# A change to a kernel

A Trainium2 kernel in raw Bass. Each change is traced through the code before it is run; then its result is given, and at the end why.

## The inputs

From the reference program:

~~~python
D_MODEL = 1024
BATCH = 1
SEQ = 1024
DEPTH = 1
DEC_BATCH = 8
DEC_SEQ = 4
PAST_LEN = 1024
PAGE_SIZE = 128
MLA_HEADS = 8
MLA_NOPE = 64
MLA_ROPE = 32
MLA_V = 64
MLA_Q_LORA = 256
MLA_KV_LORA = 128
MLA_SCALE = (MLA_NOPE + MLA_ROPE) ** -0.5
Q_BLOCK = 128
RET_HEADS = 4
RET_DK = 128
RET_DV = 128
RET_CHUNK = 128
N_EXPERTS = 64
N_GROUPS = 8
TOPK_GROUPS = 4
TOP_K = 6
EXPERT_FF = 256
SHARED_FF = 256
ROUTED_SCALE = 2.5
MOE_BLOCK = 128
ROPE_BASE = 10000.0
LN_EPS = 1e-5
RMS_EPS = 1e-6
DEEPNORM_ALPHA = (2 * DEPTH) ** 0.25
DEEPNORM_BETA = (8 * DEPTH) ** -0.25
IN_SPLITS = (MLA_Q_LORA, MLA_KV_LORA, MLA_ROPE, RET_HEADS * RET_DK, RET_HEADS * RET_DK,
             RET_HEADS * RET_DV, RET_HEADS * RET_DV, D_MODEL, D_MODEL)
IN_WIDTH = sum(IN_SPLITS)
kernel_name = 'hybrid_mla_retention_moe_deepnorm_step'
~~~

The reference program's inputs, by name, type and shape:

~~~text
x_prompt: float32 [1, 1024, 1024]
x_sample: float32 [8, 4, 1024]
cache_ckv: float32 [80, 128, 128]
cache_krope: float32 [80, 128, 32]
state_ret: float32 [8, 4, 128, 128]
page_table: int32 [8, 8]
w_in: float32 [1024, 4512]
q_norm_g: float32 [256]
w_q_up: float32 [256, 768]
kv_norm_g: float32 [128]
w_uk: float32 [128, 512]
w_uv: float32 [128, 512]
ret_gn_g: float32 [512]
w_mla_o: float32 [512, 1024]
w_ret_o: float32 [512, 1024]
w_out: float32 [1024, 1024]
ln1_g: float32 [1024]
ln1_b: float32 [1024]
w_router: float32 [1024, 64]
router_bias: float32 [64]
w_exp_gate: float32 [64, 1024, 256]
w_exp_up: float32 [64, 1024, 256]
w_exp_down: float32 [64, 256, 1024]
w_sh_gate: float32 [1024, 256]
w_sh_up: float32 [1024, 256]
w_sh_down: float32 [256, 1024]
ln2_g: float32 [1024]
ln2_b: float32 [1024]
~~~

## The kernel

This version passes the check below. Parts that the changes do not touch are left out, as marked.

~~~python
from contextlib import ExitStack
import concourse.bass as bass
from concourse import mybir
ALU = mybir.AluOpType
ACT = mybir.ActivationFunctionType
F32 = mybir.dt.float32
F32R = mybir.dt.float32r
I32 = mybir.dt.int32
U32 = mybir.dt.uint32
AX = mybir.AxisListType
P = 128
D = 1024
KD = D // P
NT = 9
# ... lines 15 to 19 left out
XT = 1056
TC = XT // 3
QL, KVL, ROPE, NOPE, VD, HEADS = 256, 128, 32, 64, 64, 8
HALF = ROPE // 2
S = 1024
DB, DQ = 8, 4
N_PHYS = 80
PAST = 1024
NE, TOPK, FF = 64, 6, 256
LIST = (NE + 1) * TOK
OVER = 52
BK_STEPS = 34
ALPHA = 2.0 ** 0.25
# ... lines 33 to 36 left out
NS = DB * DQ
# ... lines 38 to 42 left out
def project(nc, passed, x_hi, x_lo, gw_sb, gw_in, gates, rot, rot_in, a_rot, ident, id_in, a_ident, xT, w_in, w_gate, proj):
    with ExitStack() as ctx:
# ... lines 45 to 59 left out
        ps = ctx.enter_context(nc.psum_tensor("ps", [P, 4, 512], F32))
# ... lines 61 to 254 left out
def attention(nc, passed, mixT, oT, pages, early, ident, ckv, krp, nxt, a, proj, retT, gateT):
    with ExitStack() as ctx:
        sb = lambda n, s, d=F32: ctx.enter_context(nc.sbuf_tensor("t_" + n, s, d))
        sem = lambda n: nc.alloc_semaphore("t_" + n)
# ... lines 259 to 283 left out
        turned = sb("turned", [P, 16, 512])
        turned_flat = turned[:].rearrange("p a b -> p (a b)")
        cq = turned_flat[:, 0:NT * QL].rearrange("p (t c) -> p t c", t=NT)
        rt = turned_flat[:, NT * (QL + KVL):NT * (QL + KVL) + 4 * TC].rearrange("p (a s c) -> p a s c", a=2, s=2)
# ... lines 288 to 326 left out
        after = lambda m: first[m] + n_groups(m)
# ... lines 328 to 425 left out
        def _(dve):
# ... lines 427 to 439 left out
            for c in range(3):
                at = slice(c * TC, (c + 1) * TC)
                for r in range(2):
# ... lines 443 to 450 left out
                    for j in range(4):
                        part = slice(32 * j, 32 * j + 32)
# ... lines 453 to 526 left out
        def _(act):
# ... lines 528 to 559 left out
            def expo(m):
# ... lines 561 to 569 left out
                for r, h in enumerate(heads):
                    at = slice(512 * r, 512 * r + (i + 1) * P)
                    ins = s_.activation(prob[:, m % 2, at], slot(m, S)[:, at], ACT.Exp, bias=nmax[:, m % 2, r:r + 1], accum_out=sums[:, h, i:i + 1])
# ... lines 573 to 744 left out
def retention(nc, passed, x_hi, x_lo, gw_sb, gw_in, first, rot, rot_in, ident, id_in, ckv, krp, a, proj, retT, gateT, out_ret_p, out_ret_s, out_ckv_p, out_ckv_s, out_kr_p, out_kr_s):
    with ExitStack() as ctx:
# ... lines 747 to 788 left out
        ps = [ctx.enter_context(nc.psum_tensor(f"r_ps{i}", [P, 512], F32)) for i in range(6)] + gate_ps
# ... lines 790 to 803 left out
        def _(sp):
# ... lines 805 to 830 left out
            for h in range(HR):
# ... lines 832 to 850 left out
                if h == 2:
                    sp.wait_ge(ckv_ok, 1)
                    sp.dma_start(out_ckv_p.rearrange("(t p) c -> p t c", p=P), ckv[:, 0:8, :]).then_inc(lat_out, 16)
                    sp.dma_start(out_ckv_s, ckv[0:NS, 8, :]).then_inc(lat_out, 16)
                    sp.wait_ge(kr_ok, 2)
                    sp.dma_start(out_kr_p.rearrange("(t p) c -> p t c", p=P), krp[:, 0:8, NOPE:]).then_inc(lat_out, 16)
                    sp.dma_start(out_kr_s, krp[0:NS, 8, NOPE:]).then_inc(lat_out, 16)
# ... lines 858 to 869 left out
        def _(pool):
# ... lines 871 to 879 left out
            for h in range(HR):
# ... lines 881 to 885 left out
                pool.wait_ge(turned, 6 * h)
# ... lines 887 to 897 left out
                g.tensor_tensor(kds[:], kr[0:NS, 8:9, :].broadcast_to([NS, DB, P]), cols[0:NS, 1:1 + DB].unsqueeze(2).broadcast_to([NS, DB, P]), ALU.mult).then_inc(k_dec, 1)
# ... lines 899 to 904 left out
        def _(dve):
# ... lines 906 to 911 left out
            def rotate(h):
# ... lines 913 to 920 left out
                dve.wait_ge(turned, 6 * h)
# ... lines 922 to 927 left out
            def swish(h):
                for c in range(3):
# ... lines 930 to 932 left out
                    v.tensor_tensor(srg[:, h % 2, at], srg[:, h % 2, at], ps[6 + u % 2][:, 0:TC], ALU.mult).then_inc(srg_ok, 1)
# ... lines 934 to 967 left out
            for h in range(HR):
# ... lines 969 to 985 left out
                v.tensor_tensor(qd_own, qT[:, S:S + NS].rearrange("p (b q) -> p b q", b=DB), qdec[:, S:S + NS].rearrange("p (b q) -> p b q", b=DB), ALU.mult).then_inc(qs_ok, 1)
# ... lines 987 to 990 left out
                v.tensor_tensor(attT_s[:], ps[4][0:NS, 0:NS], dmask_s[:], ALU.mult).then_inc(att_ok, 1)
                dve.wait_ge(state_out, h * 32)
                for n in range(8):
# ... lines 994 to 1001 left out
                    if n == 3:
                        for g in range(2):
                            dve.wait_ge(kv_mm, h * 4 + 2 + g)
                            ins = v.scalar_tensor_tensor(st_out[:, 4 * g:4 * g + 4, :].rearrange("p b n -> p (b n)"), st_in[:, 4 * g:4 * g + 4, :].rearrange("p b n -> p (b n)"), cols[:, 10:11], ps[g][:], ALU.mult, ALU.add)
                        ins.then_inc(sto_ok, 1)
                        split(CH * h + 3)
                split(CH * h + 4)
                for n in range(NT):
# ... lines 1010 to 1017 left out
                    else:
                        dve.wait_ge(os_mm, h + 1)
                        v.bn_stats(bst[0:NS, n, :], ps[4][0:NS, P:2 * P]).then_inc(dv, 1)
# ... lines 1021 to 1031 left out
        def _(act):
            s_ = nc.scalar
            def rounded(n):
                if n < NCH:
                    act.wait_ge(gw_in[n % 2], 16 * (n // 2) + 16)
                    act.wait_ge(g_mm, 3 * max(n - 1, 0))
                    s_.copy(gw_hi[:, n % 2], gw_sb[:, n % 2]).then_inc(gw_rounded, 1)
            def unit(h, u):
# ... lines 1040 to 1043 left out
                if i == 0:
                    if c == 0 and h >= 2:
                        act.wait_ge(r_ev, 3 * (h - 1))
                    s_.activation(srg[:, h % 2, at], bank, ACT.Sigmoid).then_inc(sig_ok, 1)
# ... lines 1048 to 1051 left out
                s_.activation(g_out[:, m % 2, at], bank, ACT.Sigmoid).then_inc(g_ev, 1)
# ... lines 1053 to 1055 left out
            for h in range(HR):
# ... lines 1057 to 1062 left out
                for g in range(6):
                    dst, part = (qT, kT)[g // 3], g % 3
                    w = 512 if part < 2 else P
                    act.wait_ge(turned, h * 6 + g + 1)
                    s_.copy(dst[:, part * 512:part * 512 + w], ps[g % 2][:, 0:w]).then_inc(ev, 1)
# ... lines 1068 to 1090 left out
        def _(pe):
# ... lines 1092 to 1118 left out
            for h in range(HR):
# ... lines 1120 to 1124 left out
                for g in range(6):
                    src, part = (qr, kr)[g // 3], g % 3
# ... lines 1127 to 1136 left out
                    mm.then_inc(turned, 1)
# ... lines 1138 to 1155 left out
                t_.matmul(ps[4][0:NS, 0:NS], kT[:, S:S + NS], qT[:, S:S + NS], start=True, stop=True).then_inc(att_mm, 1)
# ... lines 1157 to 1187 left out
def mixing(nc, passed, mixT, oT, pages, nxt, wo, wo1_in, a, gateT, h_rows, base, tok_list):
    with ExitStack() as ctx:
# ... lines 1190 to 1195 left out
        rT_hi = sb("rT_hi", [P, 4, XT], F32R)
        rT_lo = sb("rT_lo", [P, 4, XT], F32R)
        r_raw, w_raw, sg0, r_in, w_in_s, sg0_in = nxt
        w_hi = sb("w_hi", [P, 2, 8, P], F32R)
        w_lo = sb("w_lo", [P, 2, 8, P], F32R)
        sg = (sg0, sb("sg1", [P, 2, XT]))
        t1 = pages[:, 5632 + 2 * XT:5632 + 2 * XT + 2 * TC].rearrange("p (u n) -> p u n", u=2)
        t2 = pages[:, 4224:4224 + 2 * TC].rearrange("p (u n) -> p u n", u=2)
# ... lines 1204 to 1212 left out
        def _(sp):
# ... lines 1214 to 1222 left out
            sp.dma_start(pages[:, 0:KD * 512].rearrange("p (k n) -> p k n", k=KD), a["w_out"].rearrange("(k p) n -> p k n", p=P)[:, :, 512:D]).then_inc(wo1_in, 16)
            for j in range(2, KD):
                sp.wait_ge(w_hi_ok, 2 * j - 2)
                sp.wait_ge(w_lo_ok, 2 * j - 2)
                sp.dma_start(w_raw[:, j % 2], a["w_mix"][j]).then_inc(w_in_s[j % 2], 16)
# ... lines 1228 to 1231 left out
        def _(pool):
            pool.dma_start(tok_list, a["list_fill"]).then_inc(filled, 16)
            for x in (h_rows, base):
                pool.dma_start(x[XT:TOK, :], a["zero_rows"][0:TOK - XT, :]).then_inc(filled, 16)
# ... lines 1236 to 1238 left out
        def _(act):
            s_ = nc.scalar
            def weights(j, q):
                act.wait_ge(w_in_s[j % 2], 16 * (j // 2) + 16)
                act.wait_ge(b_done, 3 * max(j - 1, 0))
                s_.copy(w_hi[:, j % 2, 4 * q:4 * q + 4], w_raw[:, j % 2, 4 * q:4 * q + 4]).then_inc(w_hi_ok, 1)
            weights(0, 0)
            for k in range(4):
                s_.copy(oT_hi[:, k], oT[:, k]).then_inc(o_hi_ok, 1)
            weights(0, 1)
            act.wait_ge(r_in, 64)
            for k in range(4):
                s_.copy(rT_hi[:, k], r_raw[:, k]).then_inc(r_hi_ok, 1)
# ... lines 1252 to 1256 left out
            for k in range(KD):
                s_.copy(wo_hi[:, k], wo_raw[:, k]).then_inc(wo_hi_ok, 1)
# ... lines 1259 to 1262 left out
        def _(dve):
            v = nc.vector
            def weights(j, q):
                at = slice(4 * q, 4 * q + 4)
# ... lines 1267 to 1271 left out
            def unit(j, c):
                u = 3 * j + c
                at = slice(c * TC, (c + 1) * TC)
# ... lines 1275 to 1278 left out
                v.tensor_tensor(t1[:, u % 2], sg[j % 2][:, 0, at], A[u % 3][:, 0:TC], ALU.mult).then_inc(ta_ok, 1)
                dve.wait_ge(b_done, u + 1)
                v.tensor_tensor(t2[:, u % 2], sg[j % 2][:, 1, at], B[u % 3][:, 0:TC], ALU.mult).then_inc(tb_ok, 1)
# ... lines 1282 to 1308 left out
        def _(pe):
            t_ = nc.tensor
            def part(out, w0, hi, lo, j, c):
                at = slice(c * TC, (c + 1) * TC)
                for k in range(4):
                    for s, (w, x) in enumerate(((w_hi, hi), (w_hi, lo), (w_lo, hi))):
                        mm = t_.matmul(out[:, 0:TC], w[:, j % 2, w0 + k, :], x[:, k, at], start=k == 0 and s == 0, stop=k == 3 and s == 2)
                return mm
            def a_part(j, c):
# ... lines 1318 to 1322 left out
                part(A[u % 3], 0, oT_hi, oT_lo, j, c).then_inc(a_done, 1)
            def b_part(j, c):
# ... lines 1325 to 1329 left out
                part(B[u % 3], 4, rT_hi, rT_lo, j, c).then_inc(b_done, 1)
            def first_part(out, w0, hi, lo, hi_ok, lo_ok, done):
                pe.wait_ge(w_lo_ok, w0 // 4 + 1)
                for k in range(4):
                    pe.wait_ge(hi_ok, k + 1)
                    pe.wait_ge(lo_ok, k + 1)
                    for c in range(3):
                        at = slice(c * TC, (c + 1) * TC)
                        for s, (w, x) in enumerate(((w_hi, hi), (w_hi, lo), (w_lo, hi))):
                            mm = t_.matmul(out[c][:, 0:TC], w[:, 0, w0 + k, :], x[:, k, at], start=k == 0 and s == 0, stop=k == 3 and s == 2)
# ... lines 1340 to 1347 left out
def trunk(nc, passed, begun, mixT, ident, early, wo_parts, m_parts, wb, gu_in, ready, pages, wo1_in, w_d, d_in, a, h_rows, base, tok_list, meta):
    with ExitStack() as ctx:
        sb = lambda n, s, d=F32: ctx.enter_context(nc.sbuf_tensor("m_" + n, s, d))
        sem = lambda n: nc.alloc_semaphore("m_" + n)
        G = 3
        xg, lst, list_u, list_w, g_idx, x_in_e, lists_ok, g_ok, hb_out, z_out = ready
        m_hi, m_lo, z, hb = m_parts
        wo_hi, wo_lo, wo1_hi, wo1_lo = wo_parts
        w_gu = pages[:, 0:KD * 512].rearrange("p (k n) -> p k n", k=KD)
# ... lines 1357 to 1364 stand in the diff
        mhalf = sb("mhalf", [P, 1])
        bias = sb("bias", [P, NE])
        tri = sb("tri", [P, P])
        ones = sb("ones", [P, P])
        iota = sb("iota", [P, NE + 1])
        ebase = sb("ebase", [P, NE])
# ... lines 1371 to 1397 left out
        eqk = sb("eqk", [P, NE])
        bt = sb("bt", [P, 8])
        meta_i = sb("meta_i", [P, 2], I32)
        nblk_i = sb("nblk_i", [P, 1], I32)
        Y, xT, x_turned, xT_act, xT_dve, e_gu_done = begun
        T = ctx.enter_context(nc.psum_tensor("m_T", [P, 2, 512], F32))
# ... lines 1404 to 1413 stand in the diff
        hb_in = [sem(f"hb_in{s}") for s in range(3)]
        block = ctx.enter_context(nc.Block())
        NCONST = 11
        CHOOSE, PLACE = 22, 7
# ... lines 1418 to 1423 stand in the diff
            return slice(t * P, t * P + n_of(t))
        @block.sync
        def _(sp):
            def x_rows(t):
                sp.dma_start(z[0:n_of(t), t % 3, :], a["x"][tok(t), :]).then_inc(x_in_s[t % 3], 16)
            x_rows(0)
# ... lines 1430 to 1436 left out
            sp.dma_start(w_r[:], a["w_router"].rearrange("(k p) n -> p k n", p=P)).then_inc(w_in_s, 16)
            sp.dma_start(w_sd, a["w_sh_down"].rearrange("(k p) n -> p k n", p=P)).then_inc(w_in_s, 16)
            sp.wait_ge(wo1_hi_ok, KD)
            sp.wait_ge(wo1_lo_ok, KD)
            sp.dma_start(w_gu[:, :, 0:256], a["w_sh_gate"].rearrange("(k p) n -> p k n", p=P)).then_inc(w_in_s, 16)
            sp.dma_start(w_gu[:, :, 256:512], a["w_sh_up"].rearrange("(k p) n -> p k n", p=P)).then_inc(w_in_s, 16)
            for t in range(NT):
                sp.wait_ge(h_ok, t + 1)
                sp.dma_start(h_rows[tok(t), :], z[0:n_of(t), t % 3, :]).then_inc(h_out_s[t % 3], 16)
                if t + 3 < NT:
                    sp.wait_ge(turned, 2 * t + 2)
                    sp.wait_ge(h_out_s[t % 3], 16 * (t // 3) + 16)
                    x_rows(t + 3)
            def h_again(t):
                sp.wait_ge(h_out_s[t % 3], 16 * (t // 3) + 16)
                sp.dma_start(hb[0:n_of(t), t % 3, :], h_rows[tok(t), :]).then_inc(hb_in[t % 3], 16)
            for t in range(3):
                h_again(t)
            for n, t in enumerate(ORDER):
                sp.wait_ge(base_ok, n + 1)
                sp.dma_start(base[tok(t), :], again(t)[0:n_of(t), t % 3, :]).then_inc(hb_out[t % 3] if t < 6 else z_out, 16)
# ... lines 1458 to 1461 left out
        def _(pool):
# ... lines 1463 to 1472 left out
            for t in range(NT):
                if t % G == 0:
                    pool.wait_ge(slot_ok, t // G + 1)
                for k in range(TOPK):
                    g.indirect_dma_start(tok_list, bass.IndirectOffsetOnAxis(ap=slot_c[:, t, k:k + 1], axis=0), entry[:, t, k, :], None).then_inc(listed, 16)
            pool.wait_ge(listed, 16 * TOPK * NT)
            pool.dma_start(lst[:].rearrange("e t two -> e (t two)"), tok_list.rearrange("(e t) two -> e (t two)", t=TOK)[0:NE, 0:2 * P]).then_inc(lst_in, 16)
# ... lines 1480 to 1486 left out
        def _(act):
            s_ = nc.scalar
            def rounded(t):
                n = n_of(t)
                act.wait_ge(y_done, max(t - 1, 0))
                s_.copy(m_hi[:, t % 2, :, 0:n], mixT[:, :, tok(t)]).then_inc(m_hi_ok, 1)
            def evac(t):
                n = n_of(t)
                act.wait_ge(m_lo_ok, t + 1)
                for q in range(2):
                    act.wait_ge(turned, 2 * t + q + 1)
                    s_.copy(hT[:, 4 * q:4 * q + 4, tok(t)], T[:, q, :].rearrange("p (k n) -> p k n", k=4)[:, :, 0:n]).then_inc(hT_ok, 1)
            def scores(t):
                n = n_of(t)
                act.wait_ge(r_done, t + 1)
# ... lines 1502 to 1511 stand in the diff
            for k in range(KD):
                s_.copy(wo1_hi[:, k], w_gu[:, k]).then_inc(wo1_hi_ok, 1)
            for t in range(NT):
                if t >= 3:
                    scores(t - 3)
                if t + 2 < NT:
# ... lines 1518 to 1520 left out
            act.wait_ge(y_done, NT)
            for s in range(4):
                act.dma_start(wb[s][:].rearrange("p q k n -> p (q k n)"), a["w_exp_gu"][s]).then_inc(gu_in[s], 16)
            evac(NT - 2)
            scores(NT - 3)
            scores(NT - 2)
# ... lines 1527 to 1534 stand in the diff
            act.wait_ge(x_turned, 1)
            s_.copy(xT[:, 0, 0:4, :].rearrange("p k n -> p (k n)"), Y[1][:, 0, :]).then_inc(xT_act, 1)
            act.wait_ge(meta_out, 32)
        @block.vector
        def _(dve):
            v = nc.vector
            def residue(t):
                n = n_of(t)
                dve.wait_ge(m_hi_ok, t + 1)
                v.tensor_tensor(m_lo[:, t % 2, :, 0:n], mixT[:, :, tok(t)], m_hi[:, t % 2, :, 0:n].bitcast(F32), ALU.subtract).then_inc(m_lo_ok, 1)
            def statistics(t):
# ... lines 1546 to 1548 left out
                v.scalar_tensor_tensor(z[0:n, s, :], z[0:n, s, :], ALPHA, Y[t % 2][0:n].rearrange("p a b -> p (a b)"), ALU.mult, ALU.add).then_inc(z_ok, 1)
                dve.wait_ge(z_ok, t + 1)
                v.bn_stats(bst[0:n, t, 0:6], z[0:n, s, 0:512]).then_inc(st, 1)
                v.bn_stats(bst[0:n, t, 6:12], z[0:n, s, 512:D]).then_inc(st, 1)
                dve.wait_ge(st, 3 * t + 2)
                v.bn_aggr(mv[0:n, t, :], bst[0:n, t, :]).then_inc(st, 1)
                dve.wait_ge(st, 3 * t + 3)
                v.tensor_scalar(col[0:n, t, 0:1], mv[0:n, t, 1:2], LN_EPS, None, ALU.add).then_inc(var_ok, 1)
            def normalised(t):
                n, zt = n_of(t), z[0:n_of(t), t % 3, :]
                v.scalar_tensor_tensor(zt, zt, mv[0:n, t, 0:1], g1[0:n], ALU.subtract, ALU.mult).then_inc(scaled, 1)
# ... lines 1560 to 1566 stand in the diff
                    ins.then_inc(rt, 1)
                    dve.wait_ge(rt, n[0])
                T0 = G * b
                scb = sc[:, T0:T0 + G, :]
                dve.wait_ge(sc_ok, T0 + G)
                link(v.tensor_tensor(sel[:], scb, bias[:].unsqueeze(1).broadcast_to([P, G, NE]), ALU.add))
                for t in range(G):
                    for q in range(8):
                        ins = v.max(top2[:, t, q, :], sel[:, t, 8 * q:8 * q + 8])
                link(ins)
                link(v.tensor_tensor(gs[:], top2[:, :, :, 0], top2[:, :, :, 1], ALU.add))
                for t in range(G):
                    ins = v.max(m8[:, t, :], gs[:, t, :])
                link(ins)
                for t in range(G):
                    ins = v.max_index(i8[:, t, :], m8[:, t, :], gs[:, t, :])
                link(ins)
                link(v.tensor_copy(f4[:], i8[:, :, 0:4]))
# ... lines 1585 to 1590 stand in the diff
                link(v.tensor_scalar(gm[:], gm[:], 1.0, 1e30, ALU.subtract, ALU.mult))
                link(v.tensor_tensor(sel4, sel4, gmb, ALU.add))
                for t in range(G):
                    ins = v.max(m8[:, t, :], sel[:, t, :])
                link(ins)
                for t in range(G):
                    ins = v.max_index(i8[:, t, :], m8[:, t, :], sel[:, t, :])
                link(ins)
# ... lines 1599 to 1604 stand in the diff
                link(v.tensor_tensor(cnt[:], cnt[:], valid[:, T0:T0 + G].unsqueeze(2).broadcast_to([P, G, NE]), ALU.mult))
                link(v.tensor_tensor(cum[:, 1, :], cum[:, 0, :], cnt[:, 0, :], ALU.add))
                link(v.tensor_tensor(cum[:, 2, :], cum[:, 1, :], cnt[:, 1, :], ALU.add))
                link(v.tensor_tensor(cum[:, 3, :], cum[:, 2, :], cnt[:, 2, :], ALU.add))
                for t in range(G):
                    at = slice(t * TOPK, (t + 1) * TOPK)
                    ins = v.tensor_tensor(prod[:, at, :], oh[:, at, :], sc[:, T0 + t, :].unsqueeze(1).broadcast_to([P, TOPK, NE]), ALU.mult)
                link(ins)
                link(v.tensor_reduce(w6[:].rearrange("p t k -> p (t k)"), prod[:], AX.X, ALU.add))
                assert n[0] == b * (CHOOSE + PLACE) + CHOOSE, n
            def place(b):
                n = [b * (CHOOSE + PLACE) + CHOOSE]
                def link(ins):
                    n[0] += 1
                    ins.then_inc(rt, 1)
                    dve.wait_ge(rt, n[0])
                T0 = G * b
                link(v.tensor_reduce(wsum[:, 0, :], w6[:], AX.X, ALU.add))
                link(v.reciprocal(wsum[:, 1, :], wsum[:, 0, :]))
                v.tensor_copy(entry[:, T0:T0 + G, :, 0], tid[:, T0:T0 + G].unsqueeze(2).broadcast_to([P, G, TOPK]))
                link(v.scalar_tensor_tensor(entry[:, T0:T0 + G, :, 1], w6[:], ROUTED_SCALE, wsum[:, 1, :].unsqueeze(2).broadcast_to([P, G, TOPK]), ALU.mult, ALU.mult))
                dve.wait_ge(rk_done, b + 1)
                link(v.tensor_tensor(rank[:], ebase[:].unsqueeze(1).broadcast_to([P, G, NE]), K[:, 0:G * NE].rearrange("p (t e) -> p t e", t=G), ALU.add))
                for t in range(G):
                    at = slice(t * TOPK, (t + 1) * TOPK)
                    ins = v.tensor_tensor(prod[:, at, :], oh[:, at, :], rank[:, t, :].unsqueeze(1).broadcast_to([P, TOPK, NE]), ALU.mult)
                link(ins)
                link(v.tensor_reduce(slot[:].rearrange("p t k -> p (t k)"), prod[:], AX.X, ALU.add))
                if b == NT // G - 1:
                    last = slot[:, G - 1, :]
                    v.scalar_tensor_tensor(last.unsqueeze(1), last.unsqueeze(1), valid[:, NT - 1:NT], dump[:, NT - 1, :].unsqueeze(1), ALU.mult, ALU.add).then_inc(rt_alone, 1)
                    dve.wait_ge(rt_alone, 1)
# ... lines 1637 to 1648 stand in the diff
                dve.wait_ge(d_done, i + 1)
                if t < 6:
                    dve.wait_ge(hb_in[s], 16 * (t // 3) + 16)
# ... lines 1652 to 1662 stand in the diff
            def counted():
                dve.wait_ge(tot_done, 1)
                v.tensor_scalar(total[:], K[:, 256:256 + NE], -1.0, 0.0, ALU.add, ALU.max).then_inc(bk, 1)
            def overflow():
                n = [1]
                dve.wait_ge(bk, 1)
                def link(ins):
                    n[0] += 1
                    ins.then_inc(bk, 1)
                    dve.wait_ge(bk, n[0])
# ... lines 1673 to 1698 left out
                assert n[0] == BK_STEPS, n
            residue(0)
            residue(1)
            for k in range(KD):
                dve.wait_ge(wo1_hi_ok, k + 1)
                v.tensor_tensor(wo1_lo[:, k], w_gu[:, k], wo1_hi[:, k].bitcast(F32), ALU.subtract).then_inc(wo1_lo_ok, 1)
            dve.wait_ge(c_in, 16 * NCONST)
            dve.wait_ge(pl, 3)
            residue(2)
            for t in range(NT):
                statistics(t)
                normalised(t)
# ... lines 1711 to 1734 stand in the diff
        def _(pe):
            t_ = nc.tensor
            def out(t, c):
                n = n_of(t)
                if c == 0:
                    pe.wait_ge(m_lo_ok, t + 1)
                    if t >= 2:
                        pe.wait_ge(z_ok, t - 1)
                hi, lo = ((wo_hi, wo_lo), (wo1_hi, wo1_lo))[c]
                for k in range(KD):
                    if c and t == 0:
                        pe.wait_ge(wo1_lo_ok, k + 1)
                    for s, (m, w) in enumerate(((m_hi, hi), (m_hi, lo), (m_lo, hi))):
                        mm = t_.matmul(Y[t % 2][0:n, c, :], m[:, t % 2, k, 0:n], w[:, k, :], start=k == 0 and s == 0, stop=k == KD - 1 and s == 2)
                if c:
                    mm.then_inc(y_done, 1)
            def turn(t):
                n = n_of(t)
                pe.wait_ge(h_ok, t + 1)
                pe.wait_ge(hT_ok, 2 * t)
                for q in range(2):
                    for k in range(4):
                        d = (4 * q + k) * P
                        mm = t_.transpose(T[:, q, k * P:k * P + n], z[0:n, t % 3, d:d + P], ident[0:n, 0:n])
                    mm.then_inc(turned, 1)
            def router(t):
                n = n_of(t)
                pe.wait_ge(hT_ok, 2 * t + 2)
                if t == 0:
                    pe.wait_ge(w_in_s, 64)
                pe.wait_ge(sc_ok, t)
                for k in range(KD):
                    mm = t_.matmul(R[0:n, (t % 8) * NE:(t % 8 + 1) * NE], hT[:, k, tok(t)], w_r[:, k, :], start=k == 0, stop=k == KD - 1)
                mm.then_inc(r_done, 1)
            def ranks(b):
                pe.wait_ge(rt, b * (CHOOSE + PLACE) + 20)
                if b == NT // G - 1:
# ... lines 1772 to 1799 stand in the diff
            out(0, 1)
            out(1, 1)
            pe.wait_ge(c_in, 16 * NCONST)
            for t in range(2, NT):
                out(t, 0)
                if t == 7:
                    ranks(0)
                if t >= 3:
# ... lines 1808 to 1837 stand in the diff
                mm.then_inc(x_turned, 1)
            pe.wait_ge(gu_in[0], 16)
            pe.wait_ge(xT_act, 1)
            for k in range(KD):
                if k == 4:
                    pe.wait_ge(xT_dve, 1)
                mm = t_.matmul(Y[0][:, 0, :], xT[:, 0, k, :], wb[0][:, :, k, :], start=k == 0, stop=k == KD - 1)
            mm.then_inc(e_gu_done, 1)
def experts(nc, passed, begun, acc_in, pages, ident, wb, gu_in, ready, w_d, d_in, early, ln2_in, a, h_rows, tok_list, meta, base):
    with ExitStack() as ctx:
# ... lines 1848 to 1850 left out
        xg, lst, list_u, list_w, g_idx, x_in, lists_ok, g_ok, hb_out, z_out = ready
        w_gu = wb
        GX, xT, x_turned, xT_act, xT_dve, gu_done = begun
        acc = pages[:].rearrange("p (t n) -> p t n", t=NT)
# ... lines 1855 to 1857 left out
        sig = sb("sig", [P, 2, FF])
        act_s = sb("act_s", [P, 2, FF])
        aT = sb("aT", [P, 2, 2, P])
        y_sb = sb("y_sb", [P, 2, D])
        T = [GX[1][:, i, :] for i in range(2)]
        G = [GX[0][:, i, :] for i in range(2)]
        A = ctx.enter_context(nc.psum_tensor("e_A", [P, 512], F32))
        Y = [ctx.enter_context(nc.psum_tensor(f"e_Y{i}", [P, 512], F32)) for i in range(2)]
        (over_in, over_ok, over_clear, s_ok, y_out, sig_ok, a1_ok,
         act_ok, a_turned, aT_ok, d_done, y_act, y_dve) = [sem(n) for n in
            "over_in over_ok over_clear s_ok y_out sig_ok a1_ok "
            "act_ok a_turned aT_ok d_done y_act y_dve".split()]
# ... lines 1870 to 1882 left out
        def _(sp):
            def gate_up(e, s):
                one = slice(e, e + 1) if isinstance(e, int) else bass.ds(e, 1)
                sp.dma_start(w_gu[s][:].rearrange("p q k n -> p (q k n)"), a["w_exp_gu"][one].rearrange("a p n -> p (a n)")).then_inc(gu_in[s], 16)
            def down(e, s):
                one = slice(e, e + 1) if isinstance(e, int) else bass.ds(e, 1)
                sp.dma_start(w_d[:, s].rearrange("p k n -> p (k n)"), a["w_exp_dn"][one].rearrange("a p n -> p (a n)")).then_inc(d_in[s], 16)
            for s in range(W):
                down(s, s)
# ... lines 1892 to 1895 left out
            with sp.Fori(0, more) as r:
                for s in range(W):
                    first = number(sp, sp.snap(r * W + s), 1, LIST - P)
                    sp.dma_start(over[:, bass.ds(sp.snap(r * W + s), 1), :].rearrange("p o two -> p (o two)"),
# ... lines 1900 to 1902 left out
            def refill(r, s, e):
                free = sp.snap(r * W + (s - W + 1))
                wait_alone(sp, gu_done, free)
                gate_up(e, s)
                wait_alone(sp, d_done, free)
                down(e, s)
# ... lines 1909 to 1950 left out
        def _(act):
            s_ = nc.scalar
            def gate(n, c):
                act.wait_ge(gu_done, n)
                s_.activation(sig[:, c, :], G[c][:, 0:FF], ACT.Sigmoid).then_inc(sig_ok, 1)
            def turned_act(n, c):
                act.wait_ge(a_turned, n)
                s_.copy(aT[:, c].rearrange("p k n -> p (k n)"), A[:, 0:2 * P]).then_inc(aT_ok, 1)
            def turned(n, c):
                act.wait_ge(x_turned, n)
                s_.copy(xT[:, c, 0:4, :].rearrange("p k n -> p (k n)"), T[0]).then_inc(xT_act, 1)
            def weigh(n, c, s, stored):
                act.wait_ge(d_done, n)
# ... lines 1964 to 1966 left out
                s_.activation(y_sb[:, c, 0:512], Y[0][:], ACT.Copy, scale=w_col[:, s:s + 1]).then_inc(y_act, 1)
            for s in range(W):
                if s >= 1:
                    gate(s, (s - 1) % 2)
                if s >= 2:
                    turned_act(s - 1, s % 2)
                if s >= 1:
                    turned(2 * s + 1, s % 2)
# ... lines 1975 to 1977 left out
            with act.Fori(1, more + NE // W) as r:
                for s in range(W):
                    c = s % 2
                    gate(at(act, r, W, s), 1 - c)
                    turned_act(at(act, r, W, s - 1), c)
                    turned(at(act, r, 2 * W, 2 * s + 1), c)
                    weigh(at(act, r, W, s - 1), c, (s - 2) % W, at(act, r, 16 * W, 16 * (s - 3)))
            r = act.snap(more + NE // W)
            gate(at(act, r, W, 0), 1)
            turned_act(at(act, r, W, -1), 0)
            weigh(at(act, r, W, -1), 0, 2, at(act, r, 16 * W, -48))
            turned_act(at(act, r, W, 0), 1)
            weigh(at(act, r, W, 0), 1, 3, at(act, r, 16 * W, -32))
        @block.vector
        def _(dve):
            v = nc.vector
            def take(j, s, n_in=None):
                if n_in is not None:
                    dve.wait_ge(x_in[s], n_in)
                v.tensor_copy(g_idx[s][:], col(list_u, j)).then_inc(g_ok, 1)
            def take_out(j, s):
                v.tensor_copy(s_idx[s][:], col(list_u, j)).then_inc(s_ok, 1)
                v.tensor_copy(w_col[:, s:s + 1], col(list_w, j)).then_inc(s_ok, 1)
            def gated(n, c):
                dve.wait_ge(sig_ok, n)
                v.tensor_tensor(sig[:, c, :], sig[:, c, :], G[c][:, 0:FF], ALU.mult).then_inc(a1_ok, 1)
                dve.wait_ge(a1_ok, n)
                v.tensor_tensor(act_s[:, c, :].rearrange("p (k q) -> p q k", k=2), sig[:, c, :].rearrange("p (q k) -> p q k", k=2),
                                G[c][:, FF:2 * FF].rearrange("p (q k) -> p q k", k=2), ALU.mult).then_inc(act_ok, 1)
            def turned(n, c):
                dve.wait_ge(x_turned, n)
                v.tensor_copy(xT[:, c, 4:8, :].rearrange("p k n -> p (k n)"), T[1]).then_inc(xT_dve, 1)
            def weigh(n, c, s):
                dve.wait_ge(d_done, n)
                dve.wait_ge(s_ok, at(dve, n, 2, 0))
                v.tensor_scalar(y_sb[:, c, 512:D], Y[1][:], w_col[:, s:s + 1], None, ALU.mult).then_inc(y_dve, 1)
# ... lines 2014 to 2023 left out
            v.tensor_copy(list_u[:, NE:], over[:, :, 0]).then_inc(lists_ok, 1)
            v.tensor_copy(list_w[:, NE:], over[:, :, 1]).then_inc(lists_ok, 1)
            dve.wait_ge(lists_ok, 4)
# ... lines 2027 to 2048 left out
        def _(pe):
# ... lines 2050 to 2057 left out
            def down(n, c, s, n_in, n_free):
                pe.wait_ge(d_in[s], n_in)
                pe.wait_ge(aT_ok, n)
                pe.wait_ge(y_act, n_free)
                pe.wait_ge(y_dve, n_free)
                for q in range(2):
                    for k in range(2):
                        mm = t_.matmul(Y[q][:], aT[:, c, k, :], w_d[:, s, k, q * 512:(q + 1) * 512], start=k == 0, stop=k == 1)
                mm.then_inc(d_done, 1)
            def gate_up(n, c, s, n_in):
                pe.wait_ge(gu_in[s], n_in)
                pe.wait_ge(xT_act, n)
                for k in range(KD):
                    if k == 4:
                        pe.wait_ge(xT_dve, n)
                    mm = t_.matmul(G[c], xT[:, c, k, :], w_gu[s][:, :, k, :], start=k == 0, stop=k == KD - 1)
                mm.then_inc(gu_done, 1)
            def turn_act(n, c, n_free):
                pe.wait_ge(act_ok, n)
                pe.wait_ge(aT_ok, n_free)
                for k in range(2):
                    mm = t_.transpose(A[:, k * P:(k + 1) * P], act_s[:, c, k * P:(k + 1) * P], ident[:])
                mm.then_inc(a_turned, 1)
# ... lines 2081 to 2101 left out
def finish(nc, pages, acc_in, early, ln2_in, out_p, out_s):
    with ExitStack() as ctx:
# ... lines 2104 to 2148 left out
        def _(dve):
# ... lines 2150 to 2156 left out
            def scaled(t):
# ... lines 2158 to 2171 left out
def program(nc, a, o):
# ... lines 2173 to 2181 left out
    with nc.semaphore("passed") as passed, ExitStack() as whole:
        gw_in, gu_in, x_in, hb_out, d_in, w_mix_in = [[whole.enter_context(nc.semaphore(f"{n}{s}")) for s in range(c)] for n, c in
                                      (("gw_in", 2), ("gu_in", 4), ("x_in_e", 4), ("hb_out", 3), ("d_in", 4), ("w_mix_in", 2))]
        acc_in = [whole.enter_context(nc.semaphore(f"acc_in{t}")) for t in range(NT)]
        id_in, lists_ok, g_ok, z_out, gw_rounded, gw_split, g_mm, rot_in, r_in, sg0_in, wo1_in, ln2_in, x_turned, xT_act, xT_dve, gu_done = [whole.enter_context(nc.semaphore(n)) for n in "id_in lists_ok g_ok z_out gw_rounded gw_split g_mm rot_in r_in sg0_in wo1_in ln2_in x_turned xT_act xT_dve e_gu_done".split()]
        ident = whole.enter_context(nc.sbuf_tensor("ident", [P, P], F32))
# ... lines 2188 to 2190 left out
        with (nc.sbuf_tensor("x_hi", [P, KD, XT], F32R) as x_hi, nc.sbuf_tensor("x_lo", [P, KD, XT], F32R) as x_lo,
              nc.sbuf_tensor("gw_sb", [P, 2, KD, P], F32) as gw_sb, nc.sbuf_tensor("gw_hi", [P, 2, KD, P], F32R) as gw_hi,
              nc.sbuf_tensor("gw_lo", [P, 2, KD, P], F32R) as gw_lo, nc.sbuf_tensor("rot", [P, 2, NT, 64], F32) as rot, nc.psum_tensor("gate_ps0", [P, 512], F32) as gate_ps0,
              nc.psum_tensor("gate_ps1", [P, 512], F32) as gate_ps1):
# ... lines 2195 to 2199 left out
        with nc.sbuf_tensor("mixT", [P, KD, XT], F32) as mixT, ExitStack() as ctx:
            oT = mixT[:, 4:8, :]
            pages = ctx.enter_context(nc.sbuf_tensor("pages", [P, 9216], F32))
# ... lines 2203 to 2223 left out
            lst = ctx.enter_context(nc.sbuf_tensor("lst", [NE, P, 2], F32))
            list_u = ctx.enter_context(nc.sbuf_tensor("list_u", [P, NE + OVER + 4], U32))
            list_w = ctx.enter_context(nc.sbuf_tensor("list_w", [P, NE + OVER + 4], F32))
            g_idx = [ctx.enter_context(nc.sbuf_tensor(f"g_idx{s}", [P, 1], U32)) for s in range(4)]
            ready = (xg, lst, list_u, list_w, g_idx, x_in, lists_ok, g_ok, hb_out, z_out)
            GX = [ctx.enter_context(nc.psum_tensor(n, [P, 2, 512], F32)) for n in ("e_G", "e_T")]
# ... lines 2230 to 2317 left out
~~~

## The check

Each version is built for the chip and then run in the instruction-level simulator with its race detector on. The run must end, and the outputs must be finite and agree with the reference within bounds. A version can fail by a data race, a semaphore race, a deadlock, NaN or inf, wrong values, a read of memory that it has not written, or a refusal by the build. The simulator fills memory that was never written with NaN and refuses most reads of bytes that still belong to an earlier tile.

## Change 1, to the kernel above

~~~diff
--- before.py
+++ after.py
@@ -1357,8 +1357,9 @@
         w_sd = pages[:, 4096:4096 + 2 * D].rearrange("p (k n) -> p k n", k=2)
         w_r = sb("w_r", [P, KD, NE])
         g1, b1 = early[:, 0:D], early[:, D:2 * D]
-        aT = pages[:, 6144:6144 + 2 * XT].rearrange("p (k n) -> p k n", k=2)
-        sgg = pages[:, 8256:8256 + 2 * TC].rearrange("p (k n) -> p k n", k=2)
+        aT = pages[:, 6144:6656].rearrange("p (c k n) -> p c k n", c=2, k=2)
+        sgg = pages[:, 6656:7168].rearrange("p (c n) -> p c n", c=2)
+        sact = pages[:, 7168:7680].rearrange("p (c n) -> p c n", c=2)
         bst = sb("bst", [P, NT, 12])
         mv = sb("mv", [P, NT, 2])
         col = sb("col", [P, NT, 3])
@@ -1404,10 +1405,10 @@
         RK = ctx.enter_context(nc.psum_tensor("m_RK", [P, 2, 512], F32))
         R, K = RK[:, 0, :], RK[:, 1, :]
         (w_in_s, c_in, x_in, pl, wo1_hi_ok, wo1_lo_ok, m_hi_ok, m_lo_ok, y_done, z_ok, st, var_ok, rstd_ok,
-         scaled, h_ok, h_out, turned, hT_ok, r_done, sc_ok, rt, rt_alone, rk_done, tot_done, slot_ok, listed, gu_done, sgg_ok, a1_ok, act_ok, d_done,
+         scaled, h_ok, h_out, turned, hT_ok, r_done, sc_ok, rt, rt_alone, rk_done, tot_done, slot_ok, listed, gu_done, sgg_ok, a1_ok, act_ok, a_turned, aT_ok, d_done,
          base_ok, base_out, bk, meta_out, lst_in, lists_T) = [sem(n) for n in (
             "w_in c_in x_in pl wo1_hi_ok wo1_lo_ok m_hi_ok m_lo_ok y_done z_ok st var_ok rstd_ok "
-            "scaled h_ok h_out turned hT_ok r_done sc_ok rt rt_alone rk_done tot_done slot_ok listed gu_done sgg_ok a1_ok act_ok d_done "
+            "scaled h_ok h_out turned hT_ok r_done sc_ok rt rt_alone rk_done tot_done slot_ok listed gu_done sgg_ok a1_ok act_ok a_turned aT_ok d_done "
             "base_ok base_out bk meta_out lst_in lists_T").split()]
         x_in_s = [sem(f"x_in{s}") for s in range(3)]
         h_out_s = [sem(f"h_out{s}") for s in range(3)]
@@ -1418,6 +1419,10 @@
         hT = mixT
         ORDER = (0, 1, 2, 6, 7, 8, 3, 4, 5)
         again = lambda t: hb if t < 6 else z
+        G_of = lambda i: Y[1][:, i % 2, :]
+        A_of = lambda i: R[:, 256 * (i % 2):256 * (i % 2) + 256]
+        D_of = lambda i: (T, Y[0])[i % 2]
+        STRIP, Q = 32, FF // 4
         def n_of(t):
             return P if t < NT - 1 else NS
         def tok(t):
@@ -1502,10 +1507,24 @@
                 if t == NT - 1:
                     act.wait_ge(pl, 3)
                 s_.activation(sc[0:n, t, :], R[0:n, (t % 8) * NE:(t % 8 + 1) * NE], ACT.Sigmoid).then_inc(sc_ok, 1)
-            def gate(c):
-                act.wait_ge(gu_done, c + 1)
-                act.wait_ge(a1_ok, c)
-                s_.activation(sgg, Y[0][:, :, 0:TC], ACT.Sigmoid).then_inc(sgg_ok, 1)
+            def gate(i):
+                t, c = ORDER[i], i % 2
+                act.wait_ge(gu_done, i + 1)
+                act.wait_ge(act_ok, max(i - 1, 0))
+                if t < NT - 1:
+                    s_.activation(sgg[:, c, :], G_of(i)[:, 0:FF], ACT.Sigmoid).then_inc(sgg_ok, 1)
+                else:
+                    s_.activation(sgg[:, c, 0:Q], G_of(i)[:, 0:Q], ACT.Sigmoid).then_inc(sgg_ok, 1)
+            def turned_act(i):
+                t, c = ORDER[i], i % 2
+                act.wait_ge(a_turned, i + 1)
+                act.wait_ge(d_done, max(i - 1, 0))
+                if t < NT - 1:
+                    s_.copy(aT[:, c].rearrange("p k n -> p (k n)"), A_of(i)).then_inc(aT_ok, 1)
+                else:
+                    four = A_of(i)[0:Q, 0:P].rearrange("p (k r n) -> p k r n", k=2, r=2)
+                    s_.copy(aT[0:Q, c, :, 0:NS], four[:, :, 0, :])
+                    s_.copy(aT[Q:2 * Q, c, :, 0:NS], four[:, :, 1, :]).then_inc(aT_ok, 1)
             rounded(0)
             rounded(1)
             act.wait_ge(wo1_in, 16)
@@ -1527,8 +1546,10 @@
             evac(NT - 1)
             gate(0)
             scores(NT - 1)
-            gate(1)
-            gate(2)
+            for i in range(1, NT):
+                turned_act(i - 1)
+                gate(i)
+            turned_act(NT - 1)
             act.wait_ge(bk, BK_STEPS)
             act.dma_start(meta[0:P, :], meta_i[:]).then_inc(meta_out, 16)
             act.dma_start(meta[P:P + 1, 0:1], nblk_i[0:1, :]).then_inc(meta_out, 16)
@@ -1560,7 +1581,7 @@
                 dve.wait_ge(scaled, t + 1)
                 dve.wait_ge(rstd_ok, t + 1)
                 v.scalar_tensor_tensor(zt, zt, col[0:n, t, 1:2], b1[0:n], ALU.mult, ALU.add).then_inc(h_ok, 1)
-            def choose(b):
+            def choose_groups(b):
                 n = [b * (CHOOSE + PLACE)]
                 def link(ins):
                     n[0] += 1
@@ -1585,6 +1606,13 @@
                 link(v.tensor_tensor(geq[:], iota[:, 0:8].unsqueeze(1).unsqueeze(3).broadcast_to([P, G, 8, 4]),
                                      f4[:].unsqueeze(2).broadcast_to([P, G, 8, 4]), ALU.is_equal))
                 link(v.tensor_reduce(gm[:], geq[:], AX.X, ALU.add))
+                assert n[0] == b * (CHOOSE + PLACE) + 8, n
+            def choose_experts(b):
+                n = [b * (CHOOSE + PLACE) + 8]
+                def link(ins):
+                    n[0] += 1
+                    ins.then_inc(rt, 1)
+                    dve.wait_ge(rt, n[0])
                 sel4 = sel[:].rearrange("p t (g k) -> p (t g) k", k=8)
                 gmb = gm[:].rearrange("p t g -> p (t g)").unsqueeze(2).broadcast_to([P, G * 8, 8])
                 link(v.tensor_tensor(sel4, sel4, gmb, ALU.mult))
@@ -1599,6 +1627,14 @@
                 link(v.tensor_copy(f6[:].rearrange("p (t k) -> p t k", k=TOPK), i8[:, :, 0:TOPK]))
                 link(v.tensor_tensor(oh[:], iota[:, 0:NE].unsqueeze(1).broadcast_to([P, G * TOPK, NE]),
                                      f6[:].unsqueeze(2).broadcast_to([P, G * TOPK, NE]), ALU.is_equal))
+                assert n[0] == b * (CHOOSE + PLACE) + 15, n
+            def count(b):
+                n = [b * (CHOOSE + PLACE) + 15]
+                def link(ins):
+                    n[0] += 1
+                    ins.then_inc(rt, 1)
+                    dve.wait_ge(rt, n[0])
+                T0 = G * b
                 link(v.tensor_reduce(cnt[:], oh[:].rearrange("p (t k) e -> p t e k", k=TOPK), AX.X, ALU.add))
                 if b:
                     v.tensor_copy(cum[:, 0, :], cum[:, G, :])
@@ -1637,12 +1673,14 @@
                 link(v.tensor_copy(slot_c[:, T0:T0 + G, :], slot[:]))
                 dve.sem_inc(slot_ok, 1)
                 assert n[0] == (b + 1) * (CHOOSE + PLACE), n
-            def swished(c):
-                at = slice(c * TC, (c + 1) * TC)
-                dve.wait_ge(sgg_ok, c + 1)
-                v.tensor_tensor(sgg, sgg, Y[0][:, :, 0:TC], ALU.mult).then_inc(a1_ok, 1)
-                dve.wait_ge(a1_ok, c + 1)
-                v.tensor_tensor(aT[:, :, at], sgg, Y[1][:, :, 0:TC], ALU.mult).then_inc(act_ok, 1)
+            def swished(i):
+                t, c, g = ORDER[i], i % 2, G_of(i)
+                w = FF if t < NT - 1 else Q
+                dve.wait_ge(sgg_ok, i + 1)
+                v.tensor_tensor(sgg[:, c, 0:w], sgg[:, c, 0:w], g[:, 0:w], ALU.mult).then_inc(a1_ok, 1)
+                dve.wait_ge(a1_ok, i + 1)
+                dve.wait_ge(a_turned, max(i - 1, 0))
+                v.tensor_tensor(sact[:, c, 0:w], sgg[:, c, 0:w], g[:, w:2 * w], ALU.mult).then_inc(act_ok, 1)
             def shared(i):
                 t = ORDER[i]
                 n, s, x = n_of(t), t % 3, again(t)
@@ -1652,11 +1690,11 @@
                 else:
                     dve.wait_ge(h_out_s[s], 48)
                     dve.wait_ge(turned, 2 * NT)
-                v.scalar_tensor_tensor(x[0:n, s, :], x[0:n, s, :], ALPHA, (T, RK)[i % 2][0:n].rearrange("p a b -> p (a b)"), ALU.mult, ALU.add).then_inc(base_ok, 1)
+                v.scalar_tensor_tensor(x[0:n, s, :], x[0:n, s, :], ALPHA, D_of(i)[0:n].rearrange("p a b -> p (a b)"), ALU.mult, ALU.add).then_inc(base_ok, 1)
             def first_lists():
                 dve.wait_ge(lists_T, 2)
-                v.tensor_copy(list_u[:, 0:NE], Y[1][:, 0, 0:NE]).then_inc(lists_ok, 1)
-                v.tensor_copy(list_w[:, 0:NE], Y[1][:, 1, 0:NE]).then_inc(lists_ok, 1)
+                v.tensor_copy(list_u[:, 0:NE], K[:, 0:NE]).then_inc(lists_ok, 1)
+                v.tensor_copy(list_w[:, 0:NE], K[:, NE:2 * NE]).then_inc(lists_ok, 1)
                 dve.wait_ge(lists_ok, 2)
                 for s in range(3):
                     v.tensor_copy(g_idx[s][:], list_u[:, s:s + 1]).then_inc(g_ok, 1)
@@ -1711,24 +1749,41 @@
                 if 3 <= t + 2 < NT:
                     residue(t + 2)
                 if t == 5:
-                    choose(0)
+                    choose_groups(0)
+                    choose_experts(0)
+                if t == 6:
+                    count(0)
                 if t == 7:
                     place(0)
-            choose(1)
+            choose_groups(1)
             swished(0)
+            choose_experts(1)
+            count(1)
+            swished(1)
+            shared(0)
             place(1)
-            choose(2)
-            swished(1)
+            choose_groups(2)
+            swished(2)
+            choose_experts(2)
+            shared(1)
+            count(2)
+            swished(3)
             place(2)
             counted()
-            shared(0)
-            shared(1)
+            shared(2)
+            swished(4)
+            shared(3)
+            swished(5)
+            shared(4)
+            swished(6)
+            shared(5)
             overflow()
-            swished(2)
-            for i in range(2, NT):
-                shared(i)
-                if i == 5:
-                    first_lists()
+            swished(7)
+            shared(6)
+            swished(8)
+            first_lists()
+            shared(7)
+            shared(8)
             dve.wait_ge(x_turned, 2)
             v.tensor_copy(xT[:, 0, 4:8, :].rearrange("p k n -> p (k n)"), Y[1][:, 1, :]).then_inc(xT_dve, 1)
         @block.tensor
@@ -1772,28 +1827,50 @@
                     t_.matmul(K[:, 256:256 + NE], ones[:], cum[:, G, :], start=True, stop=True).then_inc(tot_done, 1)
                 t_.matmul(K[:, 0:G * NE], tri[:], cnt[:].rearrange("p t e -> p (t e)"), start=True, stop=False)
                 t_.matmul(K[:, 0:G * NE], ones[:], cum[:, 0:G, :].rearrange("p t e -> p (t e)"), start=False, stop=True).then_inc(rk_done, 1)
-            def gate_up(c, units):
-                if c:
-                    pe.wait_ge(act_ok, c)
-                for i in units:
-                    if c == 0 and i % 2 == 0:
-                        pe.wait_ge(z_ok, NT - 1 if i else NT)
-                    for k in range(KD):
-                        mm = t_.matmul(Y[i // 2][:, i % 2, 0:TC], w_gu[:, k, i * P:(i + 1) * P], hT[:, k, c * TC:(c + 1) * TC], start=k == 0, stop=k == KD - 1)
-                if units[-1] == 1:
+            def gate_up(i, ks):
+                t = ORDER[i]
+                if ks[0] == 0:
+                    if i < 2:
+                        pe.wait_ge(z_ok, NT - 1)
+                    else:
+                        pe.wait_ge(act_ok, i - 1)
+                    if i == 0:
+                        pe.wait_ge(w_in_s, 64)
+                for k in ks:
+                    if t < NT - 1:
+                        mm = t_.matmul(G_of(i), hT[:, k, tok(t)], w_gu[:, k, :], start=k == 0, stop=k == KD - 1)
+                    else:
+                        for j in range(4):
+                            part = w_gu[:, k, :].rearrange("p (two n) -> p two n", two=2)[:, :, j * Q:(j + 1) * Q]
+                            mm = t_.matmul(G_of(i)[STRIP * j:STRIP * j + NS, 0:2 * Q], hT[:, k, tok(t)], part, start=k == 0, stop=k == KD - 1)
+                if ks[-1] == KD - 1:
                     mm.then_inc(gu_done, 1)
+            def turn_act(i):
+                t, c = ORDER[i], i % 2
+                pe.wait_ge(act_ok, i + 1)
+                if i:
+                    pe.wait_ge(aT_ok, i)
+                else:
+                    pe.wait_ge(sc_ok, NT)
+                if t < NT - 1:
+                    for k in range(2):
+                        mm = t_.transpose(A_of(i)[:, k * P:(k + 1) * P], sact[:, c, k * P:(k + 1) * P], ident[:])
+                else:
+                    mm = t_.transpose(A_of(i)[0:Q, 0:P], sact[:, c, 0:Q], ident[:])
+                mm.then_inc(a_turned, 1)
             def down(i):
                 t = ORDER[i]
                 n = n_of(t)
-                pe.wait_ge(base_ok, max(i - 1, 0))
-                if i == 0:
+                pe.wait_ge(aT_ok, i + 1)
+                if i >= 2:
+                    pe.wait_ge(base_ok, i - 1)
+                elif i == 1:
+                    pe.wait_ge(z_ok, NT)
+                else:
                     pe.wait_ge(hT_ok, 2 * NT)
-                if i == 1:
-                    pe.wait_ge(sc_ok, NT)
-                    pe.wait_ge(bk, 1)
                 for c in range(2):
                     for k in range(2):
-                        mm = t_.matmul((T, RK)[i % 2][0:n, c, :], aT[:, k, tok(t)], w_sd[:, k, c * 512:(c + 1) * 512], start=k == 0, stop=k == 1)
+                        mm = t_.matmul(D_of(i)[0:n, c, :], aT[:, i % 2, k, 0:n], w_sd[:, k, c * 512:(c + 1) * 512], start=k == 0, stop=k == 1)
                 mm.then_inc(d_done, 1)
             out(0, 0)
             out(1, 0)
@@ -1808,30 +1885,32 @@
                     router(t - 3)
                 out(t, 1)
                 turn(t - 2)
+            FIRST, SECOND = range(0, 4), range(4, KD)
             router(NT - 3)
             turn(NT - 2)
-            gate_up(0, (2, 3))
+            gate_up(0, FIRST)
             router(NT - 2)
             turn(NT - 1)
-            gate_up(0, (0, 1))
-            ranks(1)
+            gate_up(0, SECOND)
             router(NT - 1)
-            gate_up(1, (2, 3, 0, 1))
-            ranks(2)
-            pe.wait_ge(act_ok, 2)
-            down(0)
-            down(1)
-            gate_up(2, (2, 3, 0, 1))
-            down(2)
-            pe.wait_ge(act_ok, 3)
-            for i in range(3, NT):
-                down(i)
-                if i == 5:
+            for i in range(1, NT):
+                gate_up(i, FIRST)
+                turn_act(i - 1)
+                if i == 4:
+                    ranks(2)
+                gate_up(i, SECOND)
+                if i == NT - 1:
                     pe.wait_ge(lst_in, 16)
+                    pe.wait_ge(bk, 1)
                     for q in range(2):
-                        t_.transpose(Y[1][:, q, 0:NE], lst[:, :, q], ident[0:NE, 0:NE]).then_inc(lists_T, 1)
-            pe.wait_ge(lists_ok, 2)
+                        t_.transpose(K[:, q * NE:(q + 1) * NE], lst[:, :, q], ident[0:NE, 0:NE]).then_inc(lists_T, 1)
+                down(i - 1)
+                if i == 1:
+                    ranks(1)
+            turn_act(NT - 1)
+            down(NT - 1)
             pe.wait_ge(x_in_e[0], 16)
+            pe.wait_ge(base_ok, NT - 1)
             for q in range(2):
                 for k in range(4):
                     mm = t_.transpose(Y[1][:, q, k * P:(k + 1) * P], xg[0][:, (4 * q + k) * P:(4 * q + k + 1) * P], ident[:])
~~~

### Trace

1. The diff in order.
 - `pages` views: `aT` becomes [P,2,2,128] at 6144:6656, `sgg` [P,2,256] at 6656:7168, and `sact` is new at 7168:7680.
 - Semaphores: `a_turned` and `aT_ok` are new.
 - Names: `G_of` (the two banks of Y[1]), `A_of` (halves of bank R), `D_of` (T or Y[0]), `STRIP`, `Q`=64.
 - ACT: `gate(i)` per tile, new `turned_act(i)`, new tail loop.
 - DVE: `choose` is split in three, `swished(i)` is per tile, `shared` reads `D_of`, `first_lists` reads K, and the tail order is new.
 - PE: `gate_up(i, ks)`, `turn_act`, `down`, a new tail; list transposes go to K, and `wait_ge(lists_ok, 2)` goes.

2. Views. 512 words hold 2·2·128, 2·256 and 2·256. The end, 7680, is below 9216, and `w_sd` ends at 6144. The old `aT` (6144:8256) and `sgg` (to 8960) covered all these bytes in this phase, so no new region of `pages` is claimed. The total semaphore count cannot be formed from the printed lines; two are added.

3. `rt` numbering. `choose_groups`: sel, max, gs, max, max_index, f4, geq, gm = 8, matching its assert. `choose_experts`: mult, gm, add, max, max_index, f6, oh = 7, giving 15. `count`: cnt, valid, three cum, prod, w6 = 7, giving 22 = CHOOSE. `place` adds 7. `ranks(b)` waits b·29+20, which is the third cum: 20, 49, 78. All three land inside `count(b)`.

4. Does moving `count(0)` to t=6 block `ranks(0)`? PE meets it at t=7 after `out(7, 0)`. DVE trip 6 needs y_done 7 from `out(6, 1)`, earlier in PE order, and ACT's trip 6. The printed `scores(3)` there needs r_done 4 from `router(3)`, also PE trip 6. Part of that ACT trip is left out but not altered. `place(0)` at DVE trip 7 follows y_done 8, which PE issues after `ranks(0)`. No cycle.

5. First writes to the PSUM banks.
 - `gate_up(0, FIRST)` writes Y[1] bank 0 after `z_ok` 8. Tile 7 was the last odd tile, so Y[1] is free; bank 1 for i=1 has the same wait.
 - `down(0)` writes T after hT_ok 18, the last `evac`.
 - `down(1)` writes Y[0] after z_ok 9, when `statistics(8)` has read it.
 - `turn_act(0)` writes R after sc_ok 9, when all `scores` have read it.
 Splitting `gate_up` by k leaves a group open, but the router, ranks, transposes and `down` between its halves use other banks, so no start flag clears its bits.

6. Reuse in steady state, with i=4.
 - `gate_up(4)` waits act_ok 3: `swished(2)` read bank 0 to its second product, after sgg_ok 3 showed ACT finished.
 - `gate(4)` waits act_ok 3 before overwriting `sgg[:,0]`. `swished(4)` waits a_turned 3, so `turn_act(2)` has read `sact[:,0]`.
 - `turned_act(4)` waits d_done 3, so `down(2)` has read `aT[:,0]`. `down(4)` waits aT_ok 5 and base_ok 3, so `shared(2)` has read T.
 At i=0 and 1 the `max(i - 1, 0)` waits are zero, rightly: no earlier user exists.

7. Do the two halves of `A_of` collide in one bank? PE could write R[256:512] while ACT reads R[0:256], which the Trainium skill's page on PSUM calls a collision by bank and quadrant whatever the address. `turn_act(i)` waits `aT_ok, i`, which is the completion of `turned_act(i-1)`. Write and read never overlap. The K bank is separate.

8. Tile 8 (i=5, 32 rows). For strip j the moving operand is [P,2,64], gate and up columns 64j to 64j+63, giving 128 outputs on partitions 32j:32j+32. The strips start at 0, 32, 64, 96, each its own quadrant. Does start of strip 1 clear strip 0's bits? The PSUM page puts the zero region at bank × written quadrants, so no; the tensor page allows those column positions, and the PSUM page lets different column tiles share a bank. A split rhs beside a flat output already occurs in `wb[0][:, :, k, :]`.
 `gate` reads columns 0:64 and `swished` takes `g[:, 64:128]` as up; all 128 partitions were written.

9. The transpose gives A[q, 32j+n]. With j=2k+r the ff index is 128k+64r+q. The first copy fills aT partitions 0:64 with r=0, the second 64:128 with r=1: the order `w_sd`'s "(k p)" needs. The first copy carries no increment; ACT is strict FIFO, and the second's increment follows it, the form `link(ins)` also relies on. The second copy moves partitions 0:64 to 64:128; each side starts on a quadrant and has 64 rows. The skill does not state outright that a ScalarE input and output may start in different quadrants, a small residual risk.

10. Deadlock, running the tail.
 - PE `router(8)` needs sc_ok 8; ACT emits `scores(7)` before `evac(8)` and `gate(0)`, and `gate(0)` only needs gu_done 1, issued before `router(8)`.
 - i=1: `turn_act(0)` needs `swished(0)`; `down(0)` needs `turned_act(0)`; `ranks(1)` needs 49 from `count(1)`, which DVE issues ahead of `swished(1)`.
 - DVE then takes `shared(0)` (d_done 1) and `place(1)` (rk_done 2), both issued.
 - i=2, 3: `down(1)` needs no base; `down(2)` needs base_ok 1.
 - i=4: `turn_act(3)` needs act_ok 4, and DVE places `swished(3)` before `place(2)`; `ranks(2)` has 78 from `count(2)`. `shared(2)` needs d_done 3, issued in i=3.
 - i=5 to 7: `turn_act(i-1)` needs `swished(i-1)`, placed before `shared(i-1)`, and `down(i-1)` needs base_ok i-2, already made.
 - i=8: gu_done 9 precedes the lst_in wait, so `swished(8)` can run; then `first_lists` needs lists_T 2, and `shared(7)` needs d_done 8. `lst_in` rests on `place(2)`, already past.
 - Last, `down(8)` needs base_ok 7.
 No wait closes a loop.

11. List transposes into K: PE waits bk 1, from `counted`, after `place(2)` read K[0:192]. `first_lists` reads K[0:64] and K[64:128] only. Dropping the `lists_ok` wait is covered because Y[1] no longer holds the lists. The x transposes into Y[1] follow act_ok 9 via `turn_act(8)`. The closing matmul into Y[0] needs `shared(7)`, the last user of Y[0]; `wait_ge(base_ok, NT - 1)` is 8, exactly that.

12. Weights and hT: `gate_up(0)` waits w_in_s 64 (four DMAs of 16). `router(8)` waited hT_ok 18 before the i loop, and tile 0 was covered by `router(0)`. `shared` keeps its ORDER, and base_ok and d_done still total 9, so the stores on SP see the same sequence.

13. Weighing: no fault found. The riskiest new access is PE writing one half of R while ACT may read the other, closed by `pe.wait_ge(aT_ok, i)`. What remains is builder acceptance of the strip outputs and the shifted copy, and the unseen semaphore total. The forecast is a pass.

Verdict before the run: it passes the check (chance of passing: 82 in 100).

### Result

The version passed the check. It also gave the right result on a Trainium2 chip.

## Why change 1 passed

A near version deadlocked:

~~~text
DeadlockException: Deadlock detected!
simulate(): machine quiescent with 17 timeline(s) still parked — deadlock:
  core 0 I-10090: parked on SemWait { wait: SyncWait { sync_type: semaphore, id: 197, ant_name: Some("m_act_ok"), wait_mode: sem_ge_imm, wait_value: Some(3), wait_reg: None }, receive_overhead_ns: 12 }
  core 0 I-8385: parked on SemWait { wait: SyncWait { sync_type: semaphore, id: 201, ant_name: Some("m_base_ok"), wait_mode: sem_ge_imm, wait_value: Some(1), wait_reg: None }, receive_overhead_ns: 0 }
[cut]
~~~

From that version to this one:

~~~diff
--- before.py
+++ after.py
@@ -1761,7 +1761,7 @@
             count(1)
             swished(1)
-            choose_groups(2)
             shared(0)
             place(1)
+            choose_groups(2)
             swished(2)
             choose_experts(2)
~~~

The easiest place to break was the DVE tail order. Each routing piece presets its `rt` count: `choose_groups(b)` begins at `n = [b * (CHOOSE + PLACE)]`, and `link` increments `rt` by one and waits for the preset value. So the pieces must run as groups, experts, count, place, and then the next batch.

After `count(1)`, `rt` is 29 + 22 = 51. In this version `place(1)` adds 7, giving 58, and the first link of `choose_groups(2)` increments to 59 and waits for 59.

The near version put `choose_groups(2)` ahead of `shared(0)` and `place(1)`. Its first link raised `rt` to 52 and waited for 59, while the missing seven increments stood later on the same engine. DVE therefore never reached `shared(0)` or `swished(2)`.

The message fits. The `m_act_ok` wait for 3 is likely PE in `turn_act(2)`, short of `swished(2)`. The `m_base_ok` wait for 1 is likely SP's first store, short of `shared(0)`. The DVE wait itself is not among the printed lines. The rule comes from the code: `place(1)` before `choose_groups(2)` keeps the count right.

The trace in hindsight. The forecast was right. Step 10 decided it by walking the queues, with step 3 for the `rt` totals. One detail is false, without effect on the verdict: step 5 counts `down` among the work between the halves of `gate_up`, but `down(i - 1)` stands after `gate_up(i, SECOND)`. The other steps hold. The gap is that step 3 added up each piece and step 10 closed with "No wait closes a loop", yet neither set the preset start 58 of `choose_groups(2)` against the 58 reached after `place(1)`, the constraint that the near version broke. Step 4's left-out ACT lines and step 2's semaphore total were open. The build and run settle the total, the strip outputs and the copy from partitions 0:64 to 64:128 in step 9; the chip's right result supports the last two.

To carry over. When a chain whose waits use preset cumulative counts is split and its pieces are interleaved with other work on one engine, check at each piece that the semaphore already holds that piece's starting value in program order.
